# A change to a kernel

A Trainium2 kernel in raw Bass. Each change is traced through the code before it is run; then its result is given, and at the end why.

## The inputs

From the reference program:

~~~python
D_MODEL = 1024
BATCH = 1
SEQ = 512
DEPTH = 2
N_MIXERS = 2
ROPE_THETA = 500000.0
RMS_EPS = 1e-6
Q_BLOCK = 128
MLA_HEADS = 16
MLA_NOPE = 128
MLA_ROPE = 64
MLA_V = 128
MLA_QK = MLA_NOPE + MLA_ROPE
MLA_Q_LORA = 384
MLA_KV_LORA = 256
MLA_IN = MLA_Q_LORA + MLA_KV_LORA + MLA_ROPE + MLA_HEADS * MLA_V
NSA_HEADS = 16
NSA_GROUPS = 4
NSA_HPG = NSA_HEADS // NSA_GROUPS
NSA_DK = 96
NSA_DV = 64
NSA_ROT = NSA_DK // 4
CMP_LEN = 32
CMP_STRIDE = 16
SEL_LEN = 64
N_SELECT = 16
WINDOW = 512
NSA_Q_BLOCK = 64
SEL_FORCE = 1e4
NSA_SIZES = (NSA_HEADS * NSA_DK,
             NSA_GROUPS * NSA_DK, NSA_GROUPS * NSA_DV,
             NSA_GROUPS * NSA_DK, NSA_GROUPS * NSA_DV,
             NSA_GROUPS * NSA_DK, NSA_GROUPS * NSA_DV,
             3 * NSA_HEADS, NSA_HEADS * NSA_DV)
NSA_IN = sum(NSA_SIZES)
kernel_name = "hybrid_mla_nsa_gated_trunk"
_drawn_inputs = setup_inputs
def setup_inputs(seed: int = 0) -> dict:
    key = jax.random.key(seed)
    k = jax.random.split(key, 24)
    n_mla = (DEPTH + N_MIXERS - 1) // N_MIXERS
    n_nsa = (DEPTH + N_MIXERS - 2) // N_MIXERS
    def dense(kk, shape):
        return jax.random.normal(kk, shape, jnp.float32) * shape[-2] ** -0.5
    def gain(kk, shape):
        return 1.0 + 0.05 * jax.random.normal(kk, shape, jnp.float32)
    x = jax.random.normal(k[0], (BATCH, SEQ, D_MODEL), jnp.float32)
    offsets = jax.random.randint(k[1], (BATCH, 1), 0, 1024, dtype=jnp.int32)
    positions = offsets + jnp.arange(SEQ, dtype=jnp.int32)[None, :]
    return {
        "x": x,
        "positions": positions,
        "norm_g": gain(k[2], (DEPTH, D_MODEL)),
        "mla_w_in": dense(k[3], (n_mla, D_MODEL, MLA_IN)),
        "mla_g_cq": gain(k[4], (n_mla, MLA_Q_LORA)),
        "mla_w_uq": dense(k[5], (n_mla, MLA_Q_LORA, MLA_HEADS * MLA_QK)),
        "mla_g_ckv": gain(k[6], (n_mla, MLA_KV_LORA)),
        "mla_w_ukv": dense(k[7], (n_mla, MLA_KV_LORA, MLA_HEADS * (MLA_NOPE + MLA_V))),
        "mla_g_q": gain(k[8], (n_mla, MLA_QK)),
        "mla_g_k": gain(k[9], (n_mla, MLA_QK)),
        "mla_w_out": dense(k[10], (n_mla, MLA_HEADS * MLA_V, D_MODEL)),
        "nsa_w_in": dense(k[11], (n_nsa, D_MODEL, NSA_IN)),
        "nsa_g_q": gain(k[12], (n_nsa, NSA_DK)),
        "nsa_g_k": gain(k[13], (n_nsa, 3, NSA_DK)),
        "nsa_pe_k": 0.02 * jax.random.normal(k[14], (n_nsa, CMP_LEN, NSA_DK), jnp.float32),
        "nsa_w1_k": dense(k[15], (n_nsa, CMP_LEN * NSA_DK, NSA_DK)),
        "nsa_w2_k": dense(k[16], (n_nsa, NSA_DK, NSA_DK)),
        "nsa_pe_v": 0.02 * jax.random.normal(k[17], (n_nsa, CMP_LEN, NSA_DV), jnp.float32),
        "nsa_w1_v": dense(k[18], (n_nsa, CMP_LEN * NSA_DV, NSA_DV)),
        "nsa_w2_v": dense(k[19], (n_nsa, NSA_DV, NSA_DV)),
        "nsa_w_out": dense(k[20], (n_nsa, NSA_HEADS * NSA_DV, D_MODEL)),
    }
def setup_inputs(seed=0):
    import zlib
    import numpy as np
    out = dict(_drawn_inputs(seed))
    spreads = {}
    factors = {'norm_g': 3.798,
     'mla_g_cq': 8.0,
     'mla_g_ckv': 7.961,
     'mla_g_q': 8.0,
     'mla_g_k': 8.0,
     'nsa_g_q': 8.0,
     'nsa_g_k': 8.0,
     'nsa_pe_k': 8.0,
     'nsa_pe_v': 64.0}
    for name, (base, spread) in spreads.items():
        noise = np.random.default_rng([zlib.crc32(name.encode()), seed]).standard_normal(out[name].shape)
        drawn = base * np.exp(spread * noise) if base else spread * noise
        out[name] = __import__('jax').numpy.asarray(drawn.astype(out[name].dtype))
    for name, factor in factors.items():
        out[name] = (out[name] * factor).astype(out[name].dtype)
    return out
~~~

## The kernel

This version passes the check below. Parts that the changes do not touch are left out, as marked.

~~~python
from contextlib import ExitStack
import numpy as np
import concourse.bass as bass
from concourse import mybir
F32 = mybir.dt.float32
F32R = mybir.dt.float32r
BF16 = mybir.dt.bfloat16
F16 = mybir.dt.float16
I32 = mybir.dt.int32
ACT = mybir.ActivationFunctionType
ALU = mybir.AluOpType
AX = mybir.AxisListType
P = 128
SEQ, DM = 512, 1024
NT = SEQ // P
EPS = 1e-6
THETA = 500000.0
NEG = -1e30
FLOOR = -1e20
LEAST = -3e38
H = 16
NOPE, ROPE, DV0 = 128, 64, 128
QK = NOPE + ROPE
# ... lines 24 to 31 left out
G, HPG, DK, DV = 4, 4, 96, 64
ROT = DK // 4
HALF1 = ROT // 2
LCMP, STRIDE = 32, 16
NCMP = (SEQ - LCMP) // STRIDE + 1
NC = 32
QW = H * DK
KVW = 3 * G * (DK + DV)
KC, VC = 0, G * DK
CVW = G * (DK + DV)
DV1 = DV + 1
KS, VS, KW, VW = 0, G * DK, G * (DK + DV1), G * (2 * DK + DV1)
KVR = 2 * G * (DK + DV1)
PIECES = DV + DV1
GW = 3 * H
Z1 = H * DV
FREQS = HALF0 + HALF1
KP = 4
CW = 512
# ... lines 51 to 57 left out
        self.eng, self.sem, self.n, self.base = eng, sem, 0, 0
    def link(self, ins):
        ins.then_inc(self.sem, 1)
        self.n += 1
        self.eng.wait_ge(self.sem, self.base + self.n)
    def enter(self, i, steps):
        self.start, self.steps = self.base + self.n, steps
        self.base, self.n = self.start + i * steps, 0
    def leave(self, trips):
        assert self.n == self.steps, (self.n, self.steps)
        self.base, self.n = self.start + trips * self.steps, 0
# ... lines 69 to 72 left out
def trunk(nc, x, positions, inv_freq, norm_g, mla_w_in, mla_g_cq, mla_w_uq, mla_g_ckv, mla_w_ukv,
          mla_g_q, mla_g_k, mla_w_out, nsa_w_in, nsa_g_q, nsa_g_k, nsa_pe_k, nsa_w1_k, nsa_w2_k,
          nsa_pe_v, nsa_w1_v, nsa_w2_v, nsa_w_out, out):
    with ExitStack() as whole:
        names = set()
        def sem(name):
            assert name not in names
            names.add(name)
            return whole.enter_context(nc.semaphore(name))
        def sb(ctx, name, shape, dt=F32):
            return ctx.enter_context(nc.sbuf_tensor(name, shape, dt))
        keep = lambda name, shape, dt=F32: sb(whole, name, shape, dt)
        whole.enter_context(nc.allow_non_contiguous_dma(reason="gains and positions are short"))
        bank = [whole.enter_context(nc.psum_tensor(f"bank{b}", [P, 512], F32)) for b in range(8)]
        x_sb = keep("x_sb", [P, NT, DM])
        ident = keep("ident", [P, P])
# ... lines 89 to 91 left out
        cmask = keep("cmask", [P, NT, NC])
        minus_half = keep("minus_half", [P, 16])
# ... lines 94 to 103 left out
        w_hi_made, w_lo_made = sem("w_hi_made"), sem("w_lo_made")
# ... lines 105 to 113 left out
        at_slab = lambda name, kb, shape, dt=F32: nc.alloc_sbuf_tensor_at(name, shape, dt, offset=slab_at + int(kb * KB))
# ... lines 115 to 117 left out
        gates = kvr[:, :, KVR:KVR + GW]
# ... lines 119 to 122 left out
        with ExitStack() as layer:
            z_sb = at_slab("z_sb", 0, [P, NT, ZZ])
            with ExitStack() as ctx:
# ... lines 126 to 231 left out
                Z_STEPS = 7
# ... lines 233 to 286 left out
                v16_all = lambda b: kv16[:, :, 2 * (KS, KW)[b]:2 * (KS, KW)[b] + G * PIECES].rearrange(
                    "p t (g d) -> p t g d", g=G)
                v32_all = lambda b: kvr[:, :, (VS, VW)[b]:(VS, VW)[b] + G * DV1].rearrange(
                    "p t (g d) -> p t g d", g=G)[:, :, :, 0:DV]
                v_pe, v_step, v_first = sem("v_pe"), sem("v_step"), sem("v_first")
                V_FOUND, V_ROW, V_SCALED, V_REST = 4, 5, 10, 12
# ... lines 293 to 298 left out
                NM, NIN = len(mid), len(in_cols)
                def sparse_attention():
                    U = 6
# ... lines 302 to 309 left out
                    p1 = [at_slab(f"p1_{a}", 5 * a, [P, cols], F16) for a in range(2)]
                    p2 = [at_slab(f"p2_{a}", 10 + 5 * a, [P, cols], F16) for a in range(2)]
                    RING, HALF_UNIT = 4, SEQ // 2
                    SPARE = G * PIECES // 2
                    wide_of = lambda u: len(block_of[u][1]) * left_of(block_of[u][0])
                    def p32(k, u):
                        r, at = k % RING, (KS, KW)[k % RING // 2] + SPARE
                        return kvr[:, 2 * (r % 2):2 * (r % 2) + 2, at:at + wide_of(u) // 2]
                    def piece_of(p, n, u):
                        at = at_of[block_of[u][0], block_of[u][1][0]]
                        return p[n % 2][:, at:at + wide_of(u)].rearrange("p (c d) -> p c d", c=2)
# ... lines 321 to 331 stand in the diff
                    rowmax = at_slab("rowmax1", 58.5, [P, 2, NT, 2], F32R)
# ... lines 333 to 355 stand in the diff
                    o_hi = [at_slab(f"o1_hi{k}", 64 + 2 * k, [P, SEQ], F32R) for k in range(OK)]
                    o_lo = [at_slab(f"o1_lo{k}", 80 + 2 * k if k < 4 else 96 + 2 * k if k < 7 else 112, [P, SEQ], F32R)
                            for k in range(OK)]
                    turn_bank = bank[0:2]
                    out_bank = lambda c, t: bank[(2, 3, 4, 7, 5, 6, 0, 1)[NT * c + t]]
                    o1_turned, o1_hi_made, o1_lo_made = sem("o1_turned"), sem("o1_hi_made"), sem("o1_lo_made")
                    out_done, out_left, stored = sem("out_done"), sem("out_left"), sem("stored")
# ... lines 363 to 376 left out
                    def tensor(pe):
                        def turn_q(n):
# ... lines 379 to 389 left out
                        def first_scores(n, u):
                            a, k = n % 2, U * n + u
                            i, branches = tile_of[u]
                            tok, keys = slice(i * P, (i + 1) * P), (i + 1) * P
                            if u == 0:
# ... lines 395 to 402 stand in the diff
                                             start=True, stop=True).then_inc(f_done, 1)
                        def turn_max(n):
                            pe.wait_ge(max_done, U * n + U)
                            for i in range(NT):
                                last = nc.tensor.matmul(max_bank(n)[0:2, i * P:(i + 1) * P], rowmax[:, n % 2, i, :],
                                                        identr[:, :], start=True, stop=True)
                            last.then_inc(m_turned, 1)
                        def small_terms(n, u, w, b):
# ... lines 411 to 413 left out
                            dst = score_bank[(U * n + u) % 3][:, w * left:(w + 1) * left]
                            nc.tensor.matmul(dst, kT_hi[0:DK, b, g, keys], qT_lo[a][:, j * P:], start=w == 0, stop=False)
                            nc.tensor.matmul(dst, kT_lo[:, b, g, keys], qT_hi[a][0:DK, j * P:], start=False, stop=False)
                        def large_term(n, u, w, b):
# ... lines 418 to 420 left out
                            dst = score_bank[(U * n + u) % 3][:, w * left:(w + 1) * left]
                            nc.tensor.matmul(dst, kT_hi[0:rows, b, g, keys], qT_hi[a][0:rows, j * P:], start=False, stop=False)
                        def mask(n, u):
                            j, branches = block_of[u]
                            nb, left = len(branches), left_of(j)
                            dst = score_bank[(U * n + u) % 3][:, 0:nb * left].rearrange("p (b c) -> p b c", b=nb)[:, :, 0:P]
                            nc.tensor.matmul(dst, causal, identb[:, :].unsqueeze(1).to_broadcast([P, nb, P]), start=False,
                                             stop=True).then_inc(s_done, 1)
                        def scores(n, u):
                            k = U * n + u
                            if k >= 3:
                                pe.wait_ge(exp_done, k - 2)
                            for w, b in enumerate(block_of[u][1]):
# ... lines 434 to 444 stand in the diff
                            for u in range(2):
                                large_term(n, u, 0, u)
                            for u in range(2):
                                mask(n, u)
# ... lines 449 to 456 stand in the diff
                                nc.tensor.matmul(dst, qT_hi[a][0:DK, tok], kcT[:, :, n // HPG, :], start=True, stop=False)
                                last = nc.tensor.matmul(dst[:, 0:NC], qT_lo[a][:, tok], kcT[:, 0, n // HPG, :],
                                                        start=False, stop=True)
# ... lines 460 to 472 stand in the diff
                        def values(n, i, branches=(0, 1)):
                            pe.wait_ge(sub_done, U * n + (2, 4, 5, 6)[i])
                            if n and i == 0:
                                pe.wait_ge(o_left, 2 * n)
                            if n == 0 and i == 0:
# ... lines 478 to 502 stand in the diff
                                last = nc.tensor.transpose(turn_bank[k % 2][:, t * P:(t + 1) * P],
                                                           z_sb[:, t, k * P:(k + 1) * P], ident[:, :])
                            last.then_inc(o1_turned, 1)
                        def out_product(c, t, kt):
# ... lines 507 to 580 stand in the diff
                        def high(n):
                            act.wait_ge(q_turned, n + 1)
                            nc.scalar.activation(qT_hi[n % 2][0:DK, :], x_bank[0:DK, :], ACT.Copy).then_inc(q_hi, 1)
                        def exponential(n, u):
                            k = U * n + u
                            wide = wide_of(u)
                            act.wait_ge(s_done, k + 1)
                            if k >= RING:
                                act.wait_ge(sub_done, k - RING + 1)
                            src = score_bank[k % 3][:, 0:wide].rearrange("p (c d) -> p c d", c=2)
                            nc.scalar.activation(p32(k, u), src, ACT.Exp)
# ... lines 592 to 603 stand in the diff
                                                 scale=-1.0).then_inc(m_in, 1)
                        def w_high(g):
                            act.wait_ge(w_landed[g % 2], 16 * (g // 2 + 1))
                            if g >= 2:
                                act.wait_ge(out_done, NT * (g - 1))
                            nc.scalar.activation(w_hi[g % 2][:, :, :], w_raw[g % 2][:, :, :], ACT.Copy).then_inc(w_hi_made, 1)
                        def w_high_part(k):
                            if k == 0:
                                act.wait_ge(w_landed[1], 16)
                            nc.scalar.activation(w_hi[1][:, k, :], w_raw[1][:, k, :],
                                                 ACT.Copy).then_inc(w_hi_made, 1)
# ... lines 615 to 648 stand in the diff
                        return (lambda: high(0)), attend
                    def gpsimd(pool):
                        o = Order(pool, pool_s)
                        def w_low(g):
                            pool.wait_ge(w_hi_made, g + KP)
                            nc.gpsimd.tensor_tensor(w_lo[g % 2][:, :, :], w_raw[g % 2][:, :, :],
                                                    w_hi[g % 2][:, :, :].bitcast(F32), ALU.subtract).then_inc(w_lo_made, 1)
# ... lines 656 to 666 left out
                        def mix(n):
# ... lines 668 to 671 left out
                            at = z_sb[:, :, n * DV:(n + 1) * DV]
# ... lines 673 to 687 left out
                    def vector(dve):
# ... lines 689 to 693 left out
                        def maximum(n, u):
# ... lines 695 to 698 left out
                            if k >= 2:
                                dve.wait_ge(max_done, k - 1)
                            for w, b in enumerate(branches):
                                last = nc.vector.tensor_tensor_reduce(
                                    scored[k % 2][:, w * keys:(w + 1) * keys], first_bank(k)[:, w * keys:(w + 1) * keys],
                                    band[:, SEQ - keys:SEQ], 1.0, LEAST, ALU.add, ALU.max, rowmax[:, n % 2, i, b:b + 1])
# ... lines 705 to 728 stand in the diff
                                                           ALU.mult))
                        def compressed_turned(n):
                            dve.wait_ge(ct_done, n + 1)
                            nc.vector.tensor_copy(c_eT[:, :], ct_at).then_inc(ct_ready, 1)
                        def leave(n):
# ... lines 734 to 750 stand in the diff
                            if n >= OUTS:
                                dve.wait_ge(mixed, n - OUTS + 1)
                            nc.vector.tensor_tensor(o_c(n), cv_at.rearrange("p (i d) -> p i d", d=DV),
                                                    c_coef[:, :].unsqueeze(2).to_broadcast([P, NT, DV]),
                                                    ALU.mult).then_inc(cv_left, 1)
                        def o_low(k):
# ... lines 757 to 799 stand in the diff
                                at = x_sb[:, t, c * CW:(c + 1) * CW]
                                nc.vector.tensor_tensor(at, out_bank(c, t)[:, :], at, ALU.add).then_inc(out_left, 1)
                    return rows_set, sync, tensor, scalar, gpsimd, vector
                rows_set, sparse_sync, sparse_tensor, sparse_scalar, sparse_gpsimd, sparse_vector = sparse_attention()
                block = ctx.enter_context(nc.Block())
# ... lines 805 to 1066 left out
                    def values(s):
                        h, i = s // NT, s % NT
                        if s == 0:
                            pe.wait_ge(kv_out, 2 * NT)
                        pe.wait_ge(pt_ready, s + 1)
                        pe.wait_ge(o_free, s + 1)
                        for j in range(i + 1):
                            last = nc.tensor.matmul(o_bank[:, 0:DV0], probT[:, i % 2, j * P:(j + 1) * P],
                                                    kv_sb[:, h % 4 * NT + j, NOPE:WKV], start=j == 0, stop=j == i)
                        last.then_inc(pv_done, 1)
# ... lines 1077 to 1091 left out
                    def turn_o(k):
                        if k == 0:
                            pe.wait_ge(q_scaled, H // 2 * NT)
                            pe.wait_ge(kv_out, SLOTS0)
                        if k >= 4:
                            pe.wait_ge(o_lo_made, k - 3)
                        pe.wait_ge(o_free, 4 * k + 5)
                        for t in range(NT):
                            last = nc.tensor.transpose(bank[4 + k % 4][:, t * P:(t + 1) * P],
                                                       z_sb[:, t, k * P:(k + 1) * P], ident[:, :])
                        last.then_inc(o_turned, 1)
# ... lines 1103 to 1267 left out
                def _(act):
# ... lines 1269 to 1399 left out
                    def exponential(s):
                        act.wait_ge(max_done, s + 1)
                        a, i = s // NT % 2, s % NT
                        keys = (i + 1) * P
                        nc.scalar.activation(prob[:, i % 2, 0:keys], below[i % 2][:, 0:keys], ACT.Exp, scale=-1.0,
                                             bias=negmax[:, a, i:i + 1], accum_out=rowsum[:, a, i:i + 1]
                                             ).then_inc(exp_done, 1)
# ... lines 1407 to 1448 left out
                    def o_high(k):
                        act.wait_ge(o_turned, k + 1)
                        nc.scalar.activation(o_hi[:, k, :], bank[4 + k % 4][:, :], ACT.Copy).then_inc(o_hi_made, 1)
# ... lines 1452 to 1548 left out
                                    if t < len(todo):
                                        todo[t]()
# ... lines 1551 to 1557 stand in the diff
                        nc.scalar.activation(gates, gates, ACT.Tanh, scale=0.5).then_inc(gate_act, 1)
                    def kc_high():
                        act.wait_ge(kt_turned, 2 * G + 1)
                        nc.scalar.activation(kcT[:, 0, :, :], bank[4][0:DK, 0:P].rearrange("p (g n) -> p g n", g=G),
                                             ACT.Copy).then_inc(kt_hi, 1)
                    for p in range(NB - 3):
# ... lines 1564 to 1574 left out
                        if p in LATENT_AT:
                            k = LATENT_AT.index(p)
                            act.wait_ge(c_turned, k + 1)
                            nc.scalar.activation(c_hi[:, k, :], bank[4 + k % 4][:, :], ACT.Copy,
                                                 scale=g_c[:, k:k + 1]).then_inc(c_hi_made, 1)
# ... lines 1580 to 1593 left out
                def _(pool):
# ... lines 1595 to 1600 left out
                    nc.gpsimd.affine_select(out=ident[:, :], in_=z, compare_op=ALU.not_equal, fill=1.0,
                                            base=0, pattern=[[-1, P]], channel_multiplier=1).then_inc(made, 1)
                    nc.gpsimd.affine_select(out=identb[:, :], in_=z, compare_op=ALU.not_equal, fill=1.0,
                                            base=0, pattern=[[-1, P]], channel_multiplier=1)
                    nc.gpsimd.memset(band[:, 0:SEQ - P], 0.0)
# ... lines 1606 to 1614 stand in the diff
                        nc.gpsimd.tensor_tensor(w_lo[g % 2][:, :, 0:width], w_raw[g % 2][:, :, 0:width],
                                                w_hi[g % 2][:, :, 0:width].bitcast(F32), ALU.subtract).then_inc(a_lo, 1)
# ... lines 1617 to 1710 left out
                    nc.gpsimd.memset(kT_hi[DK:DK + 1, 1, :, :].bitcast(F32), 0.0).then_inc(rows_set, 1)
                    pool.wait_ge(rows_set, 1)
                    factors_at = {6: (0, 1), 7: (2, 3), 8: (4, 5), 9: (6, 7, 8), 10: (9, 10), 11: (11, 12), 12: (13, 14),
                                  13: (15, 16), 14: (17, 18, 19, 20), 15: (21, 22, 23, 24)}
                    for s in range(1, 2 * NIN):
                        if s <= 2 * NIN - 2:
                            mid_low(OUT_PIECES + 1 + s)
                        for n in factors_at.get(s, ()):
# ... lines 1719 to 1725 stand in the diff
                    sparse_gpsimd(pool)
                @block.vector
                def _(dve):
# ... lines 1729 to 1732 left out
                    nc.vector.tensor_tensor(w_lo[0][:, :, 0:CC // 2], w_raw[0][:, :, 0:CC // 2],
                                            w_hi[0][:, :, 0:CC // 2].bitcast(F32), ALU.subtract).then_inc(a_lo0, 1)
# ... lines 1735 to 1913 left out
                    def maximum(s):
                        dve.wait_ge(s_done, s + 1)
                        if s >= 2:
                            dve.wait_ge(exp_done, s - 1)
                        a, i = s // NT % 2, s % NT
                        keys = (i + 1) * P
                        nc.vector.tensor_tensor_reduce(below[i % 2][:, 0:keys], score_bank[i % 2][:, 0:keys],
                                                       band[:, SEQ - keys:SEQ], -1.0, -LEAST, ALU.add, ALU.min,
                                                       negmax[:, a, i:i + 1]).then_inc(max_done, 1)
# ... lines 1923 to 1935 left out
                    def o_low(k):
                        dve.wait_ge(o_hi_made, k + 1)
                        nc.vector.tensor_tensor(o_lo[:, k, :], bank[4 + k % 4][:, :], o_hi[:, k, :].bitcast(F32),
                                                ALU.subtract).then_inc(o_lo_made, 1)
# ... lines 1940 to 2135 left out
~~~

## The check

Each version is built for the chip and then run in the instruction-level simulator with its race detector on. The run must end, and the outputs must be finite and agree with the reference within bounds. A version can fail by a data race, a semaphore race, a deadlock, NaN or inf, wrong values, a read of memory that it has not written, or a refusal by the build. The simulator fills memory that was never written with NaN and refuses most reads of bytes that still belong to an earlier tile.

## Change 1, to the kernel above

~~~diff
--- before.py
+++ after.py
@@ -321,11 +321,10 @@
                     qT_hi = [at_slab(f"qT_hi{a}", 20 + 4 * a, [DK + 2, SEQ], F32R) for a in range(2)]
                     qT_lo = [at_slab(f"qT_lo{a}", 22 + 4 * a, [DK, SEQ], F32R) for a in range(2)]
                     o_sw = at_slab("o_sw", 28, [P, NT, 2, DV])
-                    OUTS = 3
+                    OUTS = 4
                     spare = [kvr[:, :, at:at + DV] for k in (KS, KW)
                              for at in (k + SPARE + HALF_UNIT, k + SPARE + HALF_UNIT + DV)]
                     o_c = lambda n: spare[n % OUTS]
-                    o_rest = [at_slab("o_rest", 30, [P, NT, DV])[:, 1:, :], spare[OUTS][:, 1:, :]]
                     c_s = at_slab("c_s", 31, [P, NT, NC])
                     c_e = at_slab("c_e", 31.5, [P, NT, NC])
                     c_eT = at_slab("c_eT", 58, [P, P])
@@ -333,23 +332,20 @@
                     identr = at_slab("identr", 59.25, [P, P], F32R)
                     scored = [at_slab(f"scored{a}", 60 + 2 * a, [P, SEQ]) for a in range(2)]
                     coef = at_slab("coef1", 58.625, [P, NT, 2])
-                    c_max = at_slab("c_max", 58.75, [P, NT])
+                    c_min = at_slab("c_min", 58.75, [P, NT])
+                    table_junk = at_slab("table_junk", 59.125, [P, 1])
                     c_sum = at_slab("c_sum", 58.875, [P, NT])
                     c_coef = at_slab("c_coef", 59, [P, NT])
                     score_bank, x_bank = bank[2:5], bank[7]
                     first_bank = lambda k: bank[k % 2 if k >= U else 4 + k % 2]
-                    def acc(b, i, d0, d1):
-                        return bank[5 + b][:, i * PIECES + d0:i * PIECES + d1]
-                    def acc_all(b, i0, d0, d1):
-                        one = bank[5 + b][:, i0 * PIECES + d0:i0 * PIECES + d1]
-                        lanes, (step, count) = one.ap[0], one.ap[1]
-                        return bass.AP(one.tensor, one.offset, [lanes, [PIECES * step, NT - i0], [step, count]])
+                    o_most = bank[5][:, 0:3 * 2 * DV1].rearrange("p (i b d) -> p i b d", i=3, b=2)
+                    o_last = bank[6][:, 0:2 * DV1].rearrange("p (b d) -> p b d", b=2)
                     max_bank = lambda n: bank[0] if n else bank[6]
-                    ct_at, cv_at = bank[1][:, 0:P], bank[1][:, 2 * P:2 * P + NT * DV]
+                    ct_at, cv_at = x_bank[:, 0:P], bank[6][:, 2 * DV1:2 * DV1 + NT * DV]
                     q_turned, q_hi, q_lo, rows_set = sem("q_turned1"), sem("q_hi1"), sem("q_lo1"), sem("rows_set1")
                     f_done, max_done, m_turned, m_in = sem("f_done1"), sem("max_done1"), sem("m_turned1"), sem("m_in1")
                     s_done, exp_done, pv_done, o_left = sem("s_done1"), sem("exp_done1"), sem("pv_done1"), sem("o_left")
-                    sub_done, o_copied = sem("sub_done"), sem("o_copied")
+                    sub_done = sem("sub_done")
                     c_done, c_left, c_shift, c_exp, ct_done, ct_ready, cv_done, cv_left = (sem(n) for n in (
                         "c_done", "c_left", "c_shift", "c_exp", "ct_done", "ct_ready", "cv_done", "cv_left"))
                     OK, OC = Z1 // P, DM // CW
@@ -395,8 +391,6 @@
                                 pe.wait_ge(q_hi, n + 1)
                             if k >= 2:
                                 pe.wait_ge(max_done, k - 1)
-                            if n and u == 1:
-                                pe.wait_ge(cv_left, n)
                             b0, nb = branches[0], len(branches)
                             nc.tensor.matmul(first_bank(k)[:, 0:nb * keys].rearrange("p (b c) -> p b c", b=nb),
                                              qT_hi[a][0:DK, tok], kT_hi[0:DK, b0:b0 + nb, n // HPG, 0:keys],
@@ -434,11 +428,15 @@
                                 small_terms(n, u, w, b)
                                 large_term(n, u, w, b)
                         def start_scores(n):
+                            if n == 0:
+                                pe.wait_ge(n_left, NT * NIN)
                             for u in range(2):
                                 k = U * n + u
                                 if k >= 3:
                                     pe.wait_ge(exp_done, k - 2)
                                 small_terms(n, u, 0, u)
+                            if n + 1 < H:
+                                turn_q(n + 1)
                             pe.wait_ge(m_in, n + 1)
                             if n == 0:
                                 pe.wait_ge(rows_set, 1)
@@ -449,8 +447,8 @@
                         def compressed_scores(n):
                             a = n % 2
                             pe.wait_ge(q_lo, n + 1)
-                            if n == 0:
-                                pe.wait_ge(n_left, NT * NIN)
+                            if n:
+                                pe.wait_ge(ct_ready, n)
                             for i in range(NT):
                                 tok = slice(i * P, (i + 1) * P)
                                 dst = x_bank[:, i * 2 * NC:(i + 1) * 2 * NC]
@@ -460,13 +458,14 @@
                             last.then_inc(c_done, 1)
                         def turn_compressed(n):
                             pe.wait_ge(c_exp, n + 1)
-                            if n:
-                                pe.wait_ge(max_done, U * n + U)
+                            pe.wait_ge(q_lo, min(n + 2, H))
                             nc.tensor.transpose(ct_at, c_e[:, :, :].rearrange("p i n -> p (i n)"),
                                                 ident[:, :]).then_inc(ct_done, 1)
                         def compressed_values(n):
                             pe.wait_ge(ct_ready, n + 1)
-                            if n == 0:
+                            if n:
+                                pe.wait_ge(cv_left, n)
+                            else:
                                 pe.wait_ge(spread, 16 * NT)
                             nc.tensor.matmul(cv_at, c_eT[:, :], v_diag[:, n // HPG, :, :].rearrange("p i d -> p (i d)"),
                                              start=True, stop=True).then_inc(cv_done, 1)
@@ -478,25 +477,19 @@
                                 pe.wait_ge(v_step, V_REST)
                                 pe.wait_ge(rows_set, 3)
                             for b in branches:
+                                dst = o_most[:, i, b, :] if i < 3 else o_last[:, b, :]
                                 for j in range(i + 1):
                                     at = at_of[j, b] + (i - j) * P
                                     v = v16(b, j)[:, n // HPG * PIECES:(n // HPG + 1) * PIECES]
                                     for p in (p1, p2):
-                                        first, final = j == 0 and p is p1, j == i and p is p2
-                                        if i:
-                                            last = nc.tensor.matmul(acc(b, i, -DV, DV1), p[n % 2][:, at:at + P], v,
-                                                                    start=first, stop=final)
-                                        else:
-                                            nc.tensor.matmul(acc(b, 0, 0, DV1), p[n % 2][:, at:at + P], v[:, DV:PIECES],
-                                                             start=first, stop=False)
-                                            last = nc.tensor.matmul(acc(b, 0, 0, DV), p[n % 2][:, at:at + P], v[:, 0:DV],
-                                                                    start=False, stop=final)
+                                        block = p[n % 2][:, at:at + P]
+                                        nc.tensor.matmul(dst, block, v[:, 0:DV1], start=j == 0 and p is p1, stop=False)
+                                        last = nc.tensor.matmul(dst[:, 0:DV], block, v[:, DV1:PIECES], start=False,
+                                                                stop=j == i and p is p2)
                             if i == NT - 1 and branches[-1] == 1:
                                 last.then_inc(pv_done, 1)
                         def turn_o(k):
                             pe.wait_ge(mixed, 2 * k + 2)
-                            if k == 1:
-                                pe.wait_ge(cv_left, H)
                             if k >= 2:
                                 pe.wait_ge(o1_lo_made, k - 1)
                             for t in range(NT):
@@ -507,74 +500,75 @@
                             tok, k, s = slice(t * P, (t + 1) * P), kt % KP, kt // KP
                             return mm3(nc, out_bank(c, t)[:, :], (o_hi[kt][:, tok], o_lo[kt][:, tok]),
                                        (w_hi[s][:, k, :], w_lo[s][:, k, :]), start=kt == 0, stop=kt == OK - 1)
+                        def out_tile(c, j, t):
+                            for k in range(KP):
+                                if c == 0 and t == 0:
+                                    pe.wait_ge(o1_lo_made, j * KP + k + 1)
+                                last = out_product(c, t, j * KP + k)
+                            last.then_inc(out_done, 1)
                         def out_products():
-                            for c in range(OC):
-                                for j in range(2):
-                                    pe.wait_ge(w_lo_made, 2 * c + j + 1)
-                                    for t in range(NT):
-                                        if c == 1 and j == 0 and t == 0:
-                                            pe.wait_ge(o_left, 2 * H)
-                                        for k in range(KP):
-                                            if c == 0 and t == 0:
-                                                pe.wait_ge(o1_lo_made, j * KP + k + 1)
-                                            last = out_product(c, t, j * KP + k)
-                                        last.then_inc(out_done, 1)
-                                        if c == 0 and j == 0 and t == 1:
-                                            turn_o(OK - 1)
+                            pe.wait_ge(w_lo_made, 1)
+                            pe.wait_ge(exp_done, U * H - 2)
+                            out_tile(0, 0, 0)
+                            values(H - 1, 0)
+                            values(H - 1, 1)
+                            pe.wait_ge(exp_done, U * H - 1)
+                            out_tile(0, 0, 1)
+                            turn_o(6)
+                            values(H - 1, 2)
+                            values(H - 1, 3)
+                            out_tile(0, 0, 2)
+                            pe.wait_ge(ct_ready, H)
+                            out_tile(0, 0, 3)
+                            turn_o(7)
+                            for c, j in ((0, 1), (1, 0), (1, 1)):
+                                pe.wait_ge(w_lo_made, 2 * c + j + 1)
+                                if j == 0:
+                                    pe.wait_ge(o_left, 2 * H)
+                                    pe.wait_ge(cv_left, H)
+                                for t in range(NT):
+                                    out_tile(c, j, t)
                         def ahead(u):
                             first_scores(0, u)
                             first_scores(0, u + 1)
                         def attend():
                             for n in range(H):
                                 more = n + 1 < H
+                                def beside(u):
+                                    if more:
+                                        first_scores(n + 1, u)
+                                    else:
+                                        turn_o(u)
                                 compressed_scores(n)
                                 turn_max(n)
                                 start_scores(n)
-                                if more:
-                                    turn_q(n + 1)
                                 scores(n, 2)
-                                scores(n, 3)
                                 mask(n, 2)
-                                mask(n, 3)
                                 if n:
                                     values(n - 1, 0)
-                                if more:
-                                    first_scores(n + 1, 0)
-                                else:
-                                    turn_o(0)
-                                turn_compressed(n)
+                                    values(n - 1, 1)
+                                scores(n, 3)
+                                mask(n, 3)
+                                beside(0)
+                                beside(1)
+                                if n:
+                                    values(n - 1, 2, (0,))
                                 scores(n, 4)
                                 mask(n, 4)
+                                beside(2)
                                 if n:
-                                    values(n - 1, 1)
+                                    values(n - 1, 2, (1,))
+                                turn_compressed(n)
+                                beside(3)
+                                scores(n, 5)
+                                mask(n, 5)
+                                beside(4)
                                 compressed_values(n)
                                 if n:
-                                    values(n - 1, 2)
-                                if more:
-                                    first_scores(n + 1, 1)
-                                    first_scores(n + 1, 2)
-                                else:
-                                    turn_o(1)
-                                    turn_o(2)
-                                scores(n, 5)
-                                mask(n, 5)
-                                if n:
                                     values(n - 1, 3, (0,))
-                                if more:
-                                    first_scores(n + 1, 3)
-                                    first_scores(n + 1, 4)
-                                else:
-                                    turn_o(3)
-                                    turn_o(4)
+                                beside(5)
                                 if n:
                                     values(n - 1, 3, (1,))
-                                if more:
-                                    first_scores(n + 1, 5)
-                                else:
-                                    turn_o(5)
-                            for i in range(NT):
-                                values(H - 1, i)
-                            turn_o(6)
                             out_products()
                         return (lambda: turn_q(0)), ahead, attend
                     def scalar(act):
@@ -592,12 +586,6 @@
                             if n >= 2 and u == 0:
                                 act.wait_ge(pv_done, n - 1)
                             nc.scalar.activation(piece_of(p1, n, u), src, ACT.Exp).then_inc(exp_done, 1)
-                        def copy_rest(n):
-                            act.wait_ge(pv_done, n + 1)
-                            if n:
-                                act.wait_ge(o_left, 2 * n)
-                            for b in range(2):
-                                nc.scalar.activation(o_rest[b], acc_all(b, 1, -DV, 0), ACT.Copy).then_inc(o_copied, 1)
                         def max_row(n):
                             act.wait_ge(m_turned, n + 1)
                             nc.scalar.activation(qT_hi[n % 2][DK:DK + 2, :], max_bank(n)[0:2, :], ACT.Copy,
@@ -615,34 +603,39 @@
                         def o_high(k):
                             act.wait_ge(o1_turned, k + 1)
                             nc.scalar.activation(o_hi[k][:, :], turn_bank[k % 2][:, :], ACT.Copy).then_inc(o1_hi_made, 1)
+                        def compressed_exponential(n):
+                            act.wait_ge(c_shift, n + 1)
+                            if n:
+                                act.wait_ge(cv_left, n)
+                            for i in range(NT):
+                                last = nc.scalar.activation(c_e[:, i, :], c_s[:, i, :], ACT.Exp, scale=-1.0,
+                                                            bias=c_min[:, i:i + 1], accum_out=c_sum[:, i:i + 1])
+                            last.then_inc(c_exp, 1)
                         def attend():
-                            act.wait_ge(v_step, V_REST)
+                            nc.scalar.activation(table_junk[:, :], minus_half[:, 0:1], ACT.Exp)
                             for n in range(H):
-                                if n >= 2:
-                                    copy_rest(n - 2)
                                 max_row(n)
-                                exponential(n, 0)
+                                if n == 0:
+                                    act.wait_ge(v_step, V_REST)
                                 if n + 1 < H:
                                     high(n + 1)
+                                exponential(n, 0)
+                                if n + 1 == H:
+                                    o_high(0)
+                                    o_high(1)
                                 exponential(n, 1)
-                                act.wait_ge(c_shift, n + 1)
-                                nc.scalar.activation(c_e[:, :, :], c_s[:, :, :], ACT.Exp).then_inc(c_exp, 1)
+                                compressed_exponential(n)
                                 exponential(n, 2)
+                                if n + 1 == H:
+                                    o_high(2)
                                 exponential(n, 3)
                                 if n + 1 == H:
-                                    o_high(0)
+                                    o_high(3)
                                 exponential(n, 4)
-                                if n + 1 == H:
-                                    o_high(1)
-                                    o_high(2)
                                 exponential(n, 5)
                                 if 1 <= n <= KP:
                                     w_high_part(n - 1)
-                            copy_rest(H - 2)
-                            for k in range(3, 6):
-                                o_high(k)
-                            copy_rest(H - 1)
-                            for k in range(6, OK):
+                            for k in range(4, OK):
                                 o_high(k)
                             for g in range(2, 2 * OC):
                                 w_high(g)
@@ -705,24 +698,17 @@
                             last.then_inc(max_done, 1)
                         def compressed_read(n):
                             dve.wait_ge(c_done, n + 1)
-                            if n:
-                                dve.wait_ge(c_exp, n)
                             two = x_bank[:, 0:NT * 2 * NC].rearrange("p (i s n) -> p i s n", i=NT, s=2)
-                            o.link(nc.vector.tensor_tensor(c_s[:, :, :], two[:, :, 0, :], cmask[:, :, :], ALU.add))
-                            nc.vector.tensor_tensor(c_s[:, :, :], two[:, :, 1, :], c_s[:, :, :], ALU.add).then_inc(c_left, 1)
-                        def compressed_max(n):
+                            o.link(nc.vector.tensor_tensor(c_s[:, :, :], cmask[:, :, :], two[:, :, 0, :], ALU.subtract))
+                            nc.vector.tensor_tensor(c_s[:, :, :], c_s[:, :, :], two[:, :, 1, :],
+                                                    ALU.subtract).then_inc(c_left, 1)
+                        def compressed_min(n):
                             dve.wait_ge(c_left, n + 1)
-                            o.link(nc.vector.tensor_reduce(c_max[:, :], c_s[:, :, :], AX.X, ALU.max))
-                            o.link(nc.vector.tensor_scalar(c_max[:, :], c_max[:, :], FLOOR, None, ALU.max))
-                            nc.vector.tensor_tensor(c_s[:, :, :], c_s[:, :, :],
-                                                    c_max[:, :].unsqueeze(2).to_broadcast([P, NT, NC]),
-                                                    ALU.subtract).then_inc(c_shift, 1)
-                        def compressed_sum(n):
+                            nc.vector.tensor_reduce(c_min[:, :], c_s[:, :, :], AX.X, ALU.min).then_inc(c_shift, 1)
+                        def compressed_coef(n):
                             dve.wait_ge(c_exp, n + 1)
                             if n == 0:
                                 dve.wait_ge(gate_act, 3)
-                            o.link(nc.vector.tensor_reduce(c_sum[:, :], c_e[:, :, :], AX.X, ALU.add))
-                            o.link(nc.vector.tensor_scalar(c_sum[:, :], c_sum[:, :], 1e-30, None, ALU.max))
                             o.link(nc.vector.reciprocal(c_coef[:, :], c_sum[:, :]))
                             o.link(nc.vector.tensor_tensor(c_coef[:, :], c_coef[:, :],
                                                            gates[:, :, n * 3:n * 3 + 1].rearrange("p t g -> p (t g)"),
@@ -734,17 +720,13 @@
                             dve.wait_ge(pv_done, n + 1)
                             if n:
                                 dve.wait_ge(mixed, n)
-                            for b in range(2):
-                                dve.wait_ge(o_copied, 2 * n + b + 1)
-                                o.link(nc.vector.tensor_tensor(acc_all(b, 1, 0, DV), acc_all(b, 1, 0, DV), o_rest[b],
-                                                               ALU.add))
-                                o.link(nc.vector.reciprocal(coef[:, :, b], acc_all(b, 0, DV, DV1).rearrange(
-                                    "p i d -> p (i d)")))
-                                o.link(nc.vector.tensor_tensor(coef[:, :, b], coef[:, :, b],
-                                                               gates[:, :, n * 3 + 1 + b:n * 3 + 2 + b].rearrange(
-                                                                   "p t g -> p (t g)"), ALU.mult))
-                                nc.vector.tensor_tensor(o_sw[:, :, b, :], acc_all(b, 0, 0, DV),
-                                                        coef[:, :, b].unsqueeze(2).to_broadcast([P, NT, DV]),
+                            for tiles, acc in ((slice(0, 3), o_most), (slice(3, 4), o_last.unsqueeze(1))):
+                                o.link(nc.vector.reciprocal(coef[:, tiles, :], acc[:, :, :, DV]))
+                                o.link(nc.vector.tensor_tensor(coef[:, tiles, :], coef[:, tiles, :],
+                                                               gates[:, tiles, n * 3 + 1:n * 3 + 3], ALU.mult))
+                                count = tiles.stop - tiles.start
+                                nc.vector.tensor_tensor(o_sw[:, tiles, :, :], acc[:, :, :, 0:DV],
+                                                        coef[:, tiles, :].unsqueeze(3).to_broadcast([P, count, 2, DV]),
                                                         ALU.mult).then_inc(o_left, 1)
                         def compressed_leave(n):
                             dve.wait_ge(cv_done, n + 1)
@@ -757,43 +739,50 @@
                             dve.wait_ge(o1_hi_made, k + 1)
                             nc.vector.tensor_tensor(o_lo[k][:, :], turn_bank[k % 2][:, :], o_hi[k][:, :].bitcast(F32),
                                                     ALU.subtract).then_inc(o1_lo_made, 1)
-                        dve.wait_ge(normed1, len(item))
-                        nc.vector.tensor_copy(identr[:, :], ident[:, :])
-                        for b in range(2):
+                        def rest_of_values(b):
                             dve.wait_ge(v_first, b + 1)
                             for t in range(NT):
                                 last = nc.vector.scalar_tensor_tensor(
-                                    v16_all(b)[:, t, :, 0:DV], v32_all(b)[:, t, :, :], v_scale[:, 0:1],
-                                    v16_all(b)[:, t, :, DV:2 * DV], ALU.mult, ALU.subtract)
+                                    v16_all(b)[:, t, :, DV1:PIECES], v32_all(b)[:, t, :, :], v_scale[:, 0:1],
+                                    v16_all(b)[:, t, :, 0:DV], ALU.mult, ALU.subtract)
                             last.then_inc(v_step, 1)
+                        dve.wait_ge(normed1, len(item))
+                        nc.vector.tensor_copy(identr[:, :], ident[:, :])
                         low(0)
                         for u in range(U):
                             maximum(0, u)
+                            if u % 2 and u // 2 < 2:
+                                rest_of_values(u // 2)
                         for n in range(H):
                             more = n + 1 < H
                             compressed_read(n)
                             if n >= 2:
                                 leave(n - 2)
-                            compressed_max(n)
+                            compressed_min(n)
                             if more:
                                 low(n + 1)
                                 maximum(n + 1, 0)
+                                maximum(n + 1, 1)
                             else:
                                 o_low(0)
+                                o_low(1)
                             compressed_turned(n)
-                            compressed_sum(n)
-                            compressed_leave(n)
-                            for u in range(1, U):
+                            for u in (2, 3):
                                 if more:
                                     maximum(n + 1, u)
-                                elif u <= 3:
+                                else:
                                     o_low(u)
+                            compressed_coef(n)
+                            if more:
+                                maximum(n + 1, 4)
+                            compressed_leave(n)
+                            if more:
+                                maximum(n + 1, 5)
                         leave(H - 2)
-                        o_low(4)
-                        o_low(5)
+                        for k in (4, 5, 6):
+                            o_low(k)
                         leave(H - 1)
-                        for k in range(6, OK):
-                            o_low(k)
+                        o_low(7)
                         for c in range(OC):
                             for t in range(NT):
                                 dve.wait_ge(out_done, NT * (2 * c + 1) + t + 1)
@@ -1551,7 +1540,7 @@
                     def v_high(b):
                         act.wait_ge(v_step, V_SCALED)
                         act.wait_ge(kt_turned, 2 * G)
-                        nc.scalar.activation(v16_all(b)[:, :, :, DV:2 * DV], v32_all(b), ACT.Copy,
+                        nc.scalar.activation(v16_all(b)[:, :, :, 0:DV], v32_all(b), ACT.Copy,
                                              scale=v_scale[:, 0:1]).then_inc(v_first, 1)
                     def tanh():
                         act.wait_ge(n_left, 4 * NT)
@@ -1606,9 +1595,11 @@
                     nc.gpsimd.affine_select(out=causal, in_=z, compare_op=ALU.is_ge, fill=NEG,
                                             base=0, pattern=[[-1, P]], channel_multiplier=1)
                     nc.gpsimd.affine_select(out=cmask[:, :, :], in_=z.rearrange("p (i n) -> p i n", n=NC),
-                                            compare_op=ALU.is_ge, fill=NEG, base=-(LCMP - 1),
+                                            compare_op=ALU.is_ge, fill=-NEG, base=-(LCMP - 1),
                                             pattern=[[P, NT], [-STRIDE, NC]], channel_multiplier=1
                                             ).then_inc(made, 1)
+                    pool.wait_ge(made, 2)
+                    nc.gpsimd.memset(cmask[:, :, NCMP:NC], -FLOOR)
                     def lo(g):
                         pool.wait_ge(a_hi, g + 1)
                         width = chunks[g // 2][1]
@@ -1719,7 +1710,7 @@
                             factor_item(n)
                     pool.wait_ge(kt_turned, 2 * G)
                     for b in range(2):
-                        nc.gpsimd.memset(v16_all(b)[:, :, :, 2 * DV:PIECES], 1.0).then_inc(rows_set, 1)
+                        nc.gpsimd.memset(v16_all(b)[:, :, :, DV:DV1], 1.0).then_inc(rows_set, 1)
                     pool.wait_ge(w_hi_made, 1)
                     nc.gpsimd.tensor_tensor(w_lo[0][:, :, :], w_raw[0][:, :, :], w_hi[0][:, :, :].bitcast(F32),
                                             ALU.subtract).then_inc(w_lo_made, 1)
~~~

### Trace

1. Hunks in order.
- OUTS goes from 3 to 4. `o_rest` goes, so all four `spare` slots serve `o_c`.
- `c_max` becomes `c_min`, and `table_junk` appears at 59.125 KB.
- Branch outputs move to `o_most` (bank 5, columns 0:390) and `o_last` (bank 6, columns 0:130). `ct_at` moves to bank 7, columns 0:128. `cv_at` moves to bank 6, columns 130:386.
- `o_copied` goes. `first_scores` loses its `cv_left` wait, and the `n_left` wait moves into `start_scores`, together with `turn_q(n+1)`.
- `compressed_scores` gains a `ct_ready` wait, `turn_compressed` a `q_lo` wait and `compressed_values` a `cv_left` wait.
- `values` writes DV1 columns, then adds DV more. `out_products` and `attend` are reordered on PE, ACT and DVE.
- The compressed softmax is negated and its sum comes from `accum_out`. `leave` works by tile groups. V pieces become high, ones, low. `cmask` changes sign and column 31 gets 1e20.

2. Scratch space. `table_junk` is 4 bytes at 59.125 KB. `c_coef` takes 16 bytes at 59 and `identr` starts at 59.25, so the printed neighbours are disjoint. The ACT write now precedes the `v_step` wait. Earlier tenants of that slab address are in left-out lines.

3. V layout. `v_high` writes 0:64, the memset writes 64:65 and `rest_of_values` writes 65:129. `values` reads `v[:, 0:DV1]` and `v[:, DV1:PIECES]`, 65 and 64 columns, with PIECES = 129. The first product has start at j = 0 with p1 and covers all 65 columns; later ones add. `leave` reads column 64 as the sum. `values(0,0)` waits for `v_step` V_REST and `rows_set` 3. The layouts agree.

4. Negated softmax. Is a fully masked row safe? `c_s = cmask - s1 - s2` holds 1e30, except 1e20 in column 31, so `c_min` = 1e20. exp(-c_s + c_min) is 1 in column 31 and 0 elsewhere, so `c_sum` = 1 and its reciprocal is finite. The output is zero only if row 31 of `v_diag` is zero; its writer is left out. In a row with a visible key, column 31 gives exp(-1e20) = 0.

5. WAR on the compressed buffers. The dropped `c_exp` wait in `compressed_read(n)` is replaced by `compressed_coef(n-1)`, earlier on DVE, which waits for `c_exp` n. ACT's rewrite of `c_e` and `c_sum` waits for `cv_left` n. That follows the PE transpose of n-1 and the linked reciprocal of `c_sum`.

6. Bank 7. `compressed_scores(n)` waits for `q_lo` n+1 and `ct_ready` n, so the previous transpose has been read. `turn_q(n+1)` comes next; its own waits are left out. `turn_compressed(n)` waits for `q_lo` n+2, which follows `low(n+1)`. At n = 15 the bound is 16. `out_tile(0,0,3)` writes bank 7 after `ct_ready` 16.

7. Start. `turn_max(0)` writes bank 6 before the `n_left` wait. It needs `max_done` 6, which follows all earlier DVE work. Whether every bank-6 reader of the input products was on DVE is in left-out lines. Banks 2 and 3 are behind `n_left`.

8. Deadlock over the heads. ACT `high(n+1)` needs `turn_q(n+1)`, which PE issues before waiting for `m_in`; ACT has already done `max_row(n)`. DVE `compressed_turned(n)` follows maxima 0 and 1, and PE issues those two before `turn_compressed(n)`. `beside(3)` needs maximum 1, and `beside(4)` needs maximum 2, which DVE runs after `compressed_turned`. Middle n = 5: `compressed_values(5)` needs `cv_left` 5, from `compressed_leave(4)`. No cycle.

9. Tail, n = 15. `turn_o(0)` and `turn_o(1)` precede `turn_o(2)`, which needs `o1_lo_made` 1. ACT runs `o_high(0)` after exponential 0. `scores(15,3)` needs only that exponential, so it does not wait on `o_high`. `turn_o(6)` needs `mixed` 14 and `o1_lo_made` 5; DVE's `o_low(4)` follows `leave(14)`, whose `pv_done` 15 was given in iteration 15. `turn_o(7)` needs `mixed` 16, and `values(15,3)` precedes it. The tail progresses.

10. Accumulation bits in bank 6. `compressed_values(n)` has start=True and clears the bank's bits. It sits between `values(n-1,2)`, in bank 5, and `values(n-1,3)`, so no `o_last` group is open. Each `o_last` branch group closes before the next starts. `cv_at` is one matmul, so clearing its bits later leaves its data. The sums survive.

11. Who reads bank 6 while PE writes it? After `leave(n-2)`, `values(n-1,0)` has waited for `o_left` 2(n-1), so `o_last` is free. `compressed_values(n)` waits for `cv_left` n, so the old `cv_at` is read. At n = 1, PE issues:
- `compressed_values(1)`, which gives `cv_done` 2;
- `values(0,3,(0,))`, sixteen matmuls into bank 6, columns 0:65, waiting only for `sub_done` 6;
- `beside(5)`, waiting for `max_done` 16 (k = 17);
- `values(0,3,(1,))`, sixteen more into bank 6.

DVE issues `compressed_leave(1)` on `cv_done` 2, reading bank 6, columns 130:386, on all 128 partitions. Its completion gives `cv_left` 2.

12. Does anything order those two? PE next waits for `cv_left` 2 in `compressed_values(2)`. `max_done` 16 is reached by maxima (2,0) to (2,3), which DVE runs before `compressed_leave(1)`, so it does not help. `sub_done` 6 belongs to head 0's exponentials. Nothing orders the read against the writes. `cv_done` releases DVE exactly when PE enters `values(0,3)`, so they overlap in practice. The bytes are disjoint, but bank and quadrants are the same. The Trainium skill (PSUM page) states that a TensorE write with a VectorE read in one bank and quadrant raises PSUM_COLLISION even at disjoint columns, without arbitration.

13. Did the earlier version have this? There `cv_at` was in bank 1 and `values` wrote banks 5 and 6. The next PE write into bank 1, `first_scores(n+1,1)`, waited for `cv_left` n+1. That wait went, and the new bank partner `o_last` received none. The pattern recurs at n = 1 to 15, and in `out_products` `values(15,3)` comes before the `cv_left` 16 wait.

14. Bank 5. `leave(n)` reads it after `pv_done` n+1, and `values(n+1,0)` waits for both `o_left` counts. No overlap.

15. Weighing. Deadlock, bytes and accumulation show no fault on the printed lines. Open through left-out lines are, among others, row 31 of `v_diag`, earlier tenants at 59.125 KB and bank 6 before `n_left`. The ranked fault is the unordered DVE read of `cv_at` against PE writes of `o_last` in bank 6, first met at n = 1. The forecast is a PSUM bank conflict, with doubt over whether the detector looks beyond bytes.

Verdict before the run: it fails with a data race (chance of passing: 40 in 100).

### Result

The version failed with a data race.

~~~text
PsumBankConflict: PSUM bank conflict (core 0): DVE READ(bank6) and the earlier PE WRITE(bank6) both use PSUM bank 6, partitions 0-31, and nothing orders them: the earlier instruction is PE instruction #4145 and engine DVE is only synchronized with PE instructions through #4120.
Prior Instruction I-5569 :  PE Matmult out=[dt.float32@bank6_set+65:[[512, 128], [1, 64]]] in=[dt.float16@kv16_138_set+4025:[[10688, 128], [1, 64]], dt.float16@p2_0_141_set+1664:[[2560, 128], [1, 128]]] start_tensor_calc=False stop_tensor_calc=False tile_size=(128, 128) tile_position=(0, 0) 
Current Instruction I-13602 : DVE TensorTensor wait:S[cv_done]>=2 out=[dt.float32@kvr_51_set+578:[[5344, 128], [1336, 4], [1, 64]]] in=[dt.float32@bank6_set+130:[[512, 128], [1, 256]], dt.float32@c_coef_159_set:[[4, 128], [1, 4], [0, 64]]] op=AluOpType.mult  update:S[cv_left]++1
~~~

## Trying a fix

Steps 11 and 12 found this: DVE's `cv_at` read, on `cv_done` 2, meets head 0's matmul at `bank6_set+65`, branch 1 of `o_last`, PE #4145 against #4120. `values(n, 3)` must wait until `compressed_leave(n + 1)` is done, `cv_left` n+2, at most H.

~~~diff
--- before.py
+++ after.py
@@ -472,4 +472,6 @@
                         def values(n, i, branches=(0, 1)):
                             pe.wait_ge(sub_done, U * n + (2, 4, 5, 6)[i])
+                            if i == NT - 1:
+                                pe.wait_ge(cv_left, min(n + 2, H))
                             if n and i == 0:
                                 pe.wait_ge(o_left, 2 * n)
~~~

Both branches of `o_last` now follow the read of `cv_at`. The new wait needs `compressed_leave(n + 1)`, behind maximum (n+2, 4), or `o_low(3)` in the last head; PE issues `beside(4)` and `beside(3)` before it, so no cycle shows. The last call finds `cv_left` 16 already reached. Left-out pool order and row 31 of `v_diag`, whose values were never compared, remain the doubts. Chance of passing: 77 in 100.

The patched version passed the check.

The run confirms that `cv_left` n+2 orders `values(n, 3)` after the read of `cv_at`, and that left-out pool order brings no deadlock. The patched version was not run on a chip. The patch cures the fault and gives up the overlap of that read with the last tile's products and the PE work behind them. The second branch's wait repeats the first's; one wait in `attend`, before the branch 0 call, would also do.

## Why change 1 failed

The Trainium skill's PSUM page gives the deciding rule: two engines on one bank and quadrant must be ordered, even at disjoint columns. Before the change `cv_at` shared `bank[1]` with first scores, whose `cv_left` wait ordered the read. A chip could be harmed too: by that page, a TensorE write overlapping a VectorE read there raises `PSUM_COLLISION`, and colliding reads mostly return wrong data. Not run there.

The trace in hindsight. The forecast was right. Steps 11 and 12 decided it: `cv_done` 2 releases the read, while `max_done` 16 comes from maximum (2,3), before `compressed_leave(1)` on DVE.

Step 13 overreaches where it adds `out_products` to the places where the pattern recurs. The `cv_left` 16 wait does stand after `values(15,3)`, but `turn_o(6)` stands before that call and waits for `o1_lo_made` 5. That comes from `o_low(4)`, behind `compressed_leave(15)` and `leave(14)` in DVE's FIFO, so the tail is ordered there. Heads 1 to 15 stand.

The result settles step 15's doubt: the checker looks at banks, beyond bytes. Row 31 of `v_diag`, earlier tenants at 59.125 KB and bank 6 before `n_left` rested on left-out lines. The patched version keeps those lines and passed.

To carry over. When a PSUM tile moves into another bank, list every tile in the new bank and check that any two accesses by different engines to the same bank and quadrant, reads and writes alike, are ordered, even at disjoint columns. Check too which semaphore wait guarded the old bank and whether it came along.
